# A change to a kernel

A Trainium2 kernel in Tile. Each change is traced through the code before it is run; then its result is given, and at the end why.

## The inputs

From the reference program:

~~~python
D_MODEL = 2048
BATCH = 1
SEQ = 512
DEPTH = 2
GRID_W = 64
CTX_LEN = 256
HEAD_DIM = 128
N_GROUPS = 4
GROUP_HEADS = D_MODEL // (N_GROUPS * HEAD_DIM)
GROUP_WIDTH = GROUP_HEADS * HEAD_DIM
MIX_WIDTH = N_GROUPS * GROUP_WIDTH
KV_HEADS = 2
KV_WIDTH = KV_HEADS * HEAD_DIM
DIFF_DIM = HEAD_DIM // 2
WINDOW = 128
Q_BLOCK = 128
NA_WIN_H = 8
NA_WIN_W = 16
NA_COL_BLOCK = 16
NA_KEY_COLS = NA_COL_BLOCK + NA_WIN_W
ROPE_THETA = 10000.0
EPS = 1e-6
NEG_INF = -1e30
IN_SIZES = (GROUP_WIDTH, GROUP_WIDTH, GROUP_WIDTH,
            GROUP_WIDTH, KV_WIDTH, KV_WIDTH,
            GROUP_WIDTH, GROUP_WIDTH, GROUP_WIDTH,
            GROUP_WIDTH, KV_WIDTH, KV_WIDTH,
            MIX_WIDTH)
IN_WIDTH = sum(IN_SIZES)
kernel_name = 'hybrid_parallel_group_dit_block'
_drawn_inputs = setup_inputs
def setup_inputs(seed: int = 0) -> dict:
    key = jax.random.key(seed)
    ks = jax.random.split(key, 20)
    f32 = jnp.float32
    nrm = lambda k, shape: jax.random.normal(k, shape, f32)
    return {
        'x': nrm(ks[0], (BATCH, SEQ, D_MODEL)),
        'c': nrm(ks[1], (BATCH, D_MODEL)),
        'ctx': nrm(ks[2], (BATCH, CTX_LEN, D_MODEL)),
        'c_ctx': nrm(ks[3], (D_MODEL,)),
        'w_mod': nrm(ks[4], (DEPTH, D_MODEL, 3 * D_MODEL)) * (0.5 * D_MODEL ** -0.5),
        'b_mod': nrm(ks[5], (DEPTH, 3 * D_MODEL)) * 0.02,
        'pre_norm_g': 1.0 + 0.02 * nrm(ks[6], (DEPTH, D_MODEL)),
        'w_in': nrm(ks[7], (DEPTH, D_MODEL, IN_WIDTH)) * D_MODEL ** -0.5,
        'diff_lambda_q1': nrm(ks[8], (DEPTH, DIFF_DIM)) * 0.1,
        'diff_lambda_k1': nrm(ks[9], (DEPTH, DIFF_DIM)) * 0.1,
        'diff_lambda_q2': nrm(ks[10], (DEPTH, DIFF_DIM)) * 0.1,
        'diff_lambda_k2': nrm(ks[11], (DEPTH, DIFF_DIM)) * 0.1,
        'diff_subln_g': 1.0 + 0.02 * nrm(ks[12], (DEPTH, HEAD_DIM)),
        'win_sink': nrm(ks[13], (DEPTH, GROUP_HEADS)) * 0.5,
        'na_rpb': nrm(ks[14], (DEPTH, GROUP_HEADS, 2 * NA_WIN_H - 1, 2 * NA_WIN_W - 1)) * 0.1,
        'qk_q_norm_g': 1.0 + 0.02 * nrm(ks[15], (DEPTH, HEAD_DIM)),
        'qk_k_norm_g': 1.0 + 0.02 * nrm(ks[16], (DEPTH, HEAD_DIM)),
        'w_out': nrm(ks[17], (DEPTH, MIX_WIDTH, D_MODEL)) * MIX_WIDTH ** -0.5,
        'post_norm_g': 1.0 + 0.02 * nrm(ks[18], (DEPTH, D_MODEL)),
    }
def setup_inputs(seed=0):
    import zlib
    import numpy as np
    out = dict(_drawn_inputs(seed))
    spreads = {}
    factors = {'pre_norm_g': 5.307,
     'diff_lambda_q1': 5.529,
     'diff_lambda_k1': 4.15,
     'diff_lambda_q2': 3.84,
     'diff_lambda_k2': 5.176,
     'diff_subln_g': 8.0,
     'win_sink': 8.0,
     'na_rpb': 8.0,
     'qk_q_norm_g': 8.0,
     'qk_k_norm_g': 8.0,
     'post_norm_g': 6.616}
    for name, (base, spread) in spreads.items():
        noise = np.random.default_rng([zlib.crc32(name.encode()), seed]).standard_normal(out[name].shape)
        drawn = base * np.exp(spread * noise) if base else spread * noise
        out[name] = __import__('jax').numpy.asarray(drawn.astype(out[name].dtype))
    for name, factor in factors.items():
        out[name] = (out[name] * factor).astype(out[name].dtype)
    return out
~~~

## The kernel

This version passes the check below. Parts that the changes do not touch are left out, as marked.

~~~python
import math
from contextlib import ExitStack
from itertools import zip_longest
import numpy as np
import concourse.bass as bass
import concourse.tile as tile
from concourse import mybir
F32 = mybir.dt.float32
F32R = mybir.dt.float32r
I32 = mybir.dt.int32
AF = mybir.ActivationFunctionType
ALU = mybir.AluOpType
AX = mybir.AxisListType.X
PSUM = bass.MemoryType.PSUM
P = 128
D = 2048
KT = 16
SEQ = 512
CTX = 256
TOK = SEQ + CTX
NT = SEQ // P
NC = CTX // P
DEPTH = 2
EPS = 1e-6
HSC = 128 ** -0.5
ASC = 64 ** -0.5
QA, KA, VA = 0, 4, 8
QB, KB, VB = 12, 16, 18
QC, KC, VC = 20, 24, 28
QD, KD, VD = 32, 36, 38
GATE = 40
HT = 384
ORDER = (1, 6, 2, 5, 7, 3, 4)
START = (1, 2, 6, 5, 7, 3, 4)
CHAIN = {1: 0, 2: 0, 6: 1, 5: 1, 3: 1, 7: 2, 4: 2}
FIRST, LAST = (1, 6, 7), (2, 3, 4)
RAWS = 6
def column(t):
    return (t // 2, (t % 2) * P) if t < NT else (t - NT, 2 * P)
def lat_of(x):
    return x[:, :, 0:2 * P]
def ctx_of(x):
    return x[:, :, 2 * P:HT]
class Lent:
    TAGS = {"mraw": ("wr", RAWS), "macc": ("wsum", 2)}
    def __init__(self, kernel):
        self.k = kernel
    def tile(self, shape, dtype, tag, bufs, name):
        if tag not in self.TAGS:
            return self.k.x3()
        tag, bufs = self.TAGS[tag]
        return self.k.wp.tile(shape, dtype, tag=tag, bufs=bufs, name=name)
def fit(ap, like):
    return ap.rearrange("p (h t) -> p h t", h=like.shape[1]) if len(like.shape) == 3 else ap
class Kernel:
    def __init__(self, tc, a):
        self.tc, self.nc, self.a = tc, tc.nc, a
    def later(self, n, fn):
        self.delayed.append([n, fn])
    def tick(self):
        due = [d for d in self.delayed if d[0] <= 0]
        self.delayed = [d for d in self.delayed if d[0] > 0]
        for d in self.delayed:
            d[0] -= 1
        for d in due:
            d[1]()
    def flush(self):
        while self.delayed:
            self.tick()
    def drive(self, slots, *sides):
        sides = [[x if isinstance(x, tuple) else (1, x) for x in side] for side in sides]
        total = [sum(w for w, _ in side) for side in sides]
        done, pos = [0] * len(sides), [0] * len(sides)
        for i, fn in enumerate(slots):
            fn()
            self.tick()
            for j, side in enumerate(sides):
                while done[j] < len(side) and (pos[j] * len(slots) < total[j] * (i + 1) or i == len(slots) - 1):
                    w, step = side[done[j]]
                    step()
# ... lines 81 to 89 stand in the diff
        self.lq.append((g, 0, (kind, key)))
        self.wq.append((kind, g, key))
    def weights_ahead(self):
        while self.wsplit < len(self.wq) and self.wsplit <= self.wpos + self.look:
            kind, g, key = self.wq[self.wsplit]
            if kind == "og" and not self.og_open:
                break
            if not (self.split_product(g, key) if kind == "st" else self.split_one(kind, g, key)):
                break
            self.wsplit += 1
        while self.load_one():
            pass
    def need(self, g, i):
        while i not in g:
            if not self.load_one():
                return False
        return True
    def retire(self, g, i):
        del g[i]
        self.live -= 1
    def new_pair(self):
        hi = self.wp.tile([P, 512], F32R, tag="wh", bufs=4, name="wh")
# ... lines 112 to 138 stand in the diff
                    self.sums(other)
        return True
    def split_one(self, kind, g, key):
        if not self.need(g, 0):
            return False
        raw = g[0]
        if kind == "og":
            l, s, k = key
            hi, lo = self.og[s, k] = self.og_tiles(s, k)
        else:
            hi, lo = self.new_pair()
        self.split(hi, lo, raw)
        self.retire(g, 0)
        return True
    def load_one(self):
        nc, a = self.nc, self.a
        if self.live >= self.raws or self.wload >= len(self.lq):
            return False
        g, i, (kind, key) = self.lq[self.wload]
        if kind == "og" and key not in self.stored:
# ... lines 159 to 166 stand in the diff
        else:
            l, s, k = key
            w0, w = ((0, SEQ), (SEQ, CTX))[s]
            raw = raw[:, 0:w]
            nc.sync.dma_start(raw, self.ogd[l, k, :, w0:w0 + w])
        g[i] = raw
        self.live += 1
        self.wload += 1
        return True
    def weight(self):
        self.weights_ahead()
        while self.wq[self.wpos][0] == "og":
            self.wpos += 1
            self.weights_ahead()
        w = self.ws.pop(self.wpos)
        self.wpos += 1
        return w
    def operand(self, n):
        o = (n - 1) * 8 * HT
        return [self.arena[:, o + i * 4 * HT:o + (i + 1) * 4 * HT].rearrange("p (j t) -> p j t", j=4) for i in (0, 1)]
    def og_tiles(self, s, k):
        n = self.order.index(k)
        o, w = (n * 1024, SEQ) if s == 0 else (n * 1024, CTX)
        if s and (n < 9 or n == KT - 1):
            o = KT * 1024 + min(n, 9) * 512
        return self.arena[:, o:o + w], self.arena[:, o + w:o + 2 * w]
    def bank(self, i, w=512):
        return self.ps[:, i, 0:w]
    def tbank(self):
        self.tb = (self.tb + 1) % len(self.tbanks)
        return self.ps[:, self.tbanks[self.tb], :]
    def small(self, shape):
        w = 1
        for s in shape[1:]:
            w *= s
        assert w <= 8
        t = self.sp.tile([P, 8], F32, tag="small", bufs=16, name="small")
        return t[:, :w]
    def split_to(self, dst, sl, src, scale=None):
        self.split(fit(dst["h"][:, sl], src), fit(dst["l"][:, sl], src), src, scale)
        dst["ready"] = dst.get("ready", 0) + sl.stop - sl.start
    def split_subs(self, dst, sl, src, scale=None):
        V, A = self.nc.vector, self.nc.scalar
        a, b = slice(0, 64), slice(64, P)
        def at(t, r):
            return fit(t[r, sl], src)
        if "d" not in dst:
            for t, r, o in ((dst["h"], a, b), (dst["l"], b, a)):
                A.activation(at(t, r), src[r], AF.Copy)
                V.tensor_sub(at(t, o), src[r], at(t, r).bitcast(F32))
        else:
            for t, lo, r, o in ((dst["h"], dst["l"], a, b), (dst["d"], dst["m"], b, a)):
                A.activation(at(t, r), src[r], AF.Copy, scale=scale)
                V.scalar_tensor_tensor(at(lo, r), src[r], scale, at(t, r).bitcast(F32), op0=ALU.mult, op1=ALU.subtract)
                A.activation(at(t, o), src[r], AF.Copy, scale=scale)
                A.activation(at(lo, o), at(lo, r).bitcast(F32), AF.Copy)
        dst["ready"] = dst.get("ready", 0) + sl.stop - sl.start
    def split(self, hi, lo, src, scale=None):
        nc = self.nc
        if scale is None:
            nc.scalar.activation(hi, src, AF.Copy)
            nc.vector.tensor_sub(lo, src, hi.bitcast(F32))
        else:
            nc.scalar.activation(hi, src, AF.Copy, scale=scale)
            nc.vector.scalar_tensor_tensor(lo, src, scale, hi.bitcast(F32), op0=ALU.mult, op1=ALU.subtract)
    def mm3(self, out, lh, ll, rh, rl, start, stop, parts=False):
        mm = self.nc.tensor.matmul
        mm(out, lh, rh, start=start, stop=False, skip_group_check=parts)
        mm(out, lh, rl, start=False, stop=False, skip_group_check=parts)
        return mm(out, ll, rh, start=False, stop=stop, skip_group_check=parts)
    def run(self):
        tc, nc, a = self.tc, self.nc, self.a
        with ExitStack() as es:
            base = self.base = es.enter_context(tc.tile_pool(name="base", bufs=1))
            self.wp = es.enter_context(tc.tile_pool(name="wp", bufs=1))
            self.cp = es.enter_context(tc.tile_pool(name="cp", bufs=1))
            self.sp = es.enter_context(tc.tile_pool(name="sp", bufs=1))
            self.dp = es.enter_context(tc.tile_pool(name="dp", bufs=1, space=bass.MemoryType.DRAM))
            psp = es.enter_context(tc.tile_pool(name="psp", bufs=1, space=PSUM))
            self.ps = psp.tile([P, 8, 512], F32, name="ps")
            self.delayed = []
            self.wq, self.lq, self.ws = [], [], {}
            self.wpos = self.wsplit = self.wload = self.live = 0
            self.og, self.stored = {}, set()
            self.raws, self.og_open, self.anchors = RAWS, False, [None, None]
# ... lines 252 to 285 left out
    def plan(self):
        self.units = []
        for kind, q0, k0, v0, g0 in (("A", QA, KA, VA, 0), ("D", QD, KD, VD, 12), ("B", QB, KB, VB, 4), ("C", QC, KC, VC, 8)):
            for h in range(4):
                kv = h if kind in "AC" else h // 2
                pairs = [(("k", k0 + kv), ("v", v0 + kv))] if kind in "AC" or h % 2 == 0 else []
                self.units.append((kind, h, g0 + h, pairs + [(("q", q0 + h), ("g", GATE + g0 + h))]))
        self.order = [u[2] for u in self.units]
        for l in range(DEPTH):
            pairs = [p for u in self.units for p in u[3]]
            for i, ((_, b1), (_, b2)) in enumerate(pairs):
                self.push_pair(l, 0, b1, b2, ORDER if i else START)
# ... lines 298 to 308 left out
    def mod_columns(self, l, kind, c4, ps):
# ... lines 310 to 312 left out
        ns = ps.shape[2]
        if kind == 2:
            t = self.small([P, ns, 4])
            cols = t.rearrange("p (s j) -> p s j", s=ns)
            for s in range(ns):
                nc.vector.tensor_add(cols[:, s], ps[:, :, s], bcol)
# ... lines 319 to 327 left out
        for s in range(ns):
            if kind == 0:
                nc.vector.tensor_add(self.mB[:, l, s, k], ps[:, :, s], bcol)
                continue
            t = self.small([P, 4])
            nc.vector.tensor_add(t, ps[:, :, s], bcol)
            nc.vector.scalar_tensor_tensor(self.mA[:, l, s, k], t, 1.0, self.preg[:, l, k], op0=ALU.add, op1=ALU.mult)
    def mod_steps(self, jobs):
# ... lines 336 to 345 left out
        def step(i):
# ... lines 347 to 354 left out
            raw = raws.pop(i)
            for acc, s in zip(accs[j], streams):
                col = self.sc[:, k, s:s + 1]
                if k == 0:
                    nc.vector.tensor_scalar(acc, raw, col, None, op0=ALU.mult)
                else:
                    nc.vector.scalar_tensor_tensor(acc, raw, col, acc, op0=ALU.mult, op1=ALU.add)
        out = []
        for i, (j, k) in enumerate(seq):
            out.append(lambda i=i: step(i))
# ... lines 365 to 367 left out
    def mod_finish(self, job, accs, fold=True):
        nc = self.nc
        l, kind, c4, streams = job
        ns = len(streams)
        if not fold or ns == 1:
            ps = self.tbank()
            for j in range(4):
                for i in range(ns):
                    nc.tensor.matmul(ps[:, ns * j + i:ns * j + i + 1], accs[i][:, j * P:(j + 1) * P], self.ones[:, 0:1], start=True, stop=True)
            self.mod_columns(l, kind, c4, ps[:, 0:4 * ns].rearrange("p (j s) -> p j s", s=ns))
# ... lines 378 to 385 left out
        def sums():
            ps = self.tbank()
            for j in range(4):
                nc.tensor.matmul(ps[:, ns * j:ns * j + ns], t[:, j * P:(j + 1) * P], col, start=True, stop=True)
            self.mod_columns(l, kind, c4, ps[:, 0:4 * ns].rearrange("p (j s) -> p j s", s=ns))
        self.later(2, sums)
    def heads_setup(self):
        nc, a, base = self.nc, self.a, self.base
        self.nlam = base.tile([P, DEPTH], F32, name="nlam")
        self.subg = base.tile([P, DEPTH], F32, name="subg")
        self.qg = base.tile([P, DEPTH], F32, name="qg")
        self.kg = base.tile([P, DEPTH], F32, name="kg")
        self.sink = base.tile([P, DEPTH, 8], F32, name="sink")
        nc.sync.dma_start(self.subg, a["subg"])
        nc.sync.dma_start(self.qg, a["qg"])
        nc.sync.dma_start(self.kg, a["kg"])
        nc.sync.dma_start(self.sink[:, :, 0:4], a["sink"].partition_broadcast(P))
        nc.vector.tensor_scalar(self.sink[:, :, 4:8], self.sink[:, :, 0:4], -1.0, None, op0=ALU.mult)
        with self.tc.tile_pool(name="lam", bufs=1, reuse_waits="tile") as lp:
            lt = lp.tile([P, 4, DEPTH, 64], F32, name="lt")
            pr = lp.tile([P, 2, DEPTH, 64], F32, name="pr")
            sm = lp.tile([P, 2, DEPTH], F32, name="sm")
            nc.sync.dma_start(lt, a["lam"].partition_broadcast(P))
            for i in range(2):
                nc.vector.tensor_mul(pr[:, i], lt[:, 2 * i], lt[:, 2 * i + 1])
            nc.vector.reduce_sum(sm, pr, axis=AX)
            nc.scalar.activation(sm, sm, AF.Exp)
            nc.vector.tensor_sub(self.nlam, sm[:, 1], sm[:, 0])
        for l in range(DEPTH):
            li = 0.8 - 0.6 * math.exp(-0.3 * l)
            nc.vector.tensor_scalar(self.nlam[:, l:l + 1], self.nlam[:, l:l + 1], li, None, op0=ALU.subtract)
            nc.vector.tensor_scalar(self.subg[:, l:l + 1], self.subg[:, l:l + 1], 0.5 * (1.0 - li), None, op0=ALU.mult)
    def rsqrt(self, r, x, then=None):
        V = self.nc.vector
        u = self.small(r.shape)
        def newton():
            V.tensor_mul(u, r, r)
            V.scalar_tensor_tensor(u, u, -0.5, x, op0=ALU.mult, op1=ALU.mult)
            V.scalar_tensor_tensor(r, u, 1.5, r, op0=ALU.add, op1=ALU.mult)
        V.tensor_scalar(r.bitcast(I32), x.bitcast(I32), 1, None, op0=ALU.logical_shift_right)
        V.tensor_scalar(r.bitcast(I32), r.bitcast(I32), -1.0, 1597463007.0, op0=ALU.mult, op1=ALU.add)
        if then is None:
            for _ in range(3):
                newton()
        else:
            for n in range(3):
                self.later(n, newton)
            self.later(2, then)
    def rstd_of(self, out, ss, n, eps=EPS, then=None):
        x = self.small(out.shape)
        self.nc.vector.tensor_scalar(x, ss, 1.0 / n, eps, op0=ALU.mult, op1=ALU.add)
        self.rsqrt(out, x, then)
    def context_n(self, k, tiles, t):
        nc = self.nc
        for i, ht in enumerate(tiles):
            nc.tensor.transpose(t[:, i * P:(i + 1) * P], ht[:, k * P:(k + 1) * P], self.ident)
        cn = self.op.tile([P, CTX], F32, tag="cn", bufs=3, name="cn")
        nc.scalar.activation(cn, t, AF.Copy)
        nc.sync.dma_start(self.cnd[k], cn)
    def token_n(self, l, k, tiles, n, t):
        nc = self.nc
        nc.sync.dma_start(ctx_of(n), self.cnd[k].rearrange("p (h t) -> p h t", h=2))
        for i, ht in enumerate(tiles):
            nc.tensor.transpose(t[:, i * P:(i + 1) * P], ht[:, k * P:(k + 1) * P], self.ident)
        for s, view, src in ((0, lat_of(n), fit(t, n)), (1, ctx_of(n), ctx_of(n))):
            nc.scalar.activation(view, src, AF.Identity, scale=self.mA[:, l, s, k:k + 1], bias=self.mB[:, l, s, k:k + 1])
    def token_half(self, l, k, tiles, h, n, t):
        nc = self.nc
        nc.sync.dma_start(n[:, 2 * P:HT], self.cnd[k, :, h * P:(h + 1) * P])
        for i in range(2):
            nc.tensor.transpose(t[:, i * P:(i + 1) * P], tiles[2 * h + i][:, k * P:(k + 1) * P], self.ident)
        for s, view, src in ((0, n[:, 0:2 * P], t[:, 0:2 * P]), (1, n[:, 2 * P:HT], n[:, 2 * P:HT])):
            nc.scalar.activation(view, src, AF.Identity, scale=self.mA[:, l, s, k:k + 1], bias=self.mB[:, l, s, k:k + 1])
    def token_sums(self, ns, ts, what):
        add = self.nc.vector
        def step(j):
            (b11, b12), (b21, b22) = ns[j], ns[4 + j]
            x, y = ts[j]
            if what == 1:
                add.tensor_sub(x, b12, b11)
                add.tensor_sub(y, b22, x)
# ... lines 467 to 473 stand in the diff
        def step(j):
            if n in (1, 2, 3):
# ... lines 476 to 482 stand in the diff
        out[6] += self.token_sums(ns, ts, 4)
        out[5] += self.token_sums(ns, ts, 3)
        return out
    def plain(self, j):
        o = j * 2 * TOK
        return [[self.arena[:, o + i * TOK + a:o + i * TOK + b] for i in (0, 1)] for a, b in ((0, SEQ), (SEQ, TOK))]
    def second(self, ns):
        def step(j):
            for (hi, lo), src in zip(self.plain(j), (lat_of(ns[j]), ctx_of(ns[j]))):
                self.split(fit(hi, src), fit(lo, src), src)
        return {n: [lambda j=j: step(j) for j in (2 * n - 2, 2 * n - 1)] for n in (1, 2, 3, 4)}
    def prologue(self):
        tc, nc, a = self.tc, self.nc, self.a
        self.stage = ExitStack()
        ph = self.ph = self.mp = self.stage.enter_context(tc.tile_pool(name="ph0", bufs=1, reuse_waits="tile"))
        raws, xs = {}, []
        seq = [(c4, kind, kk) for c4 in range(2) for kk in range(8) for kind in (1, 0)]
        self.np = 0
        def load(upto):
            while self.np < min(upto, len(seq)):
                c4, kind, kk = seq[self.np]
                raw = raws[seq[self.np]] = ph.tile([P, 2, 512], F32, tag="mr", bufs=5, name="mr")
                col0 = kind * D + c4 * 512
                nc.sync.dma_start(raw, a["w_mod"][0, kk * 256:(kk + 1) * 256, col0:col0 + 512].rearrange("(k p) c -> p k c", p=P))
                self.np += 1
        def load_x(k):
            x = ph.tile([P, 2, HT], F32, tag="x", bufs=KT, name="x")
            nc.sync.dma_start(lat_of(x), a["xt"][k, :, 0:SEQ].rearrange("p (h t) -> p h t", h=2))
            nc.sync.dma_start(ctx_of(x), a["xt"][k, :, SEQ:TOK].rearrange("p (h t) -> p h t", h=2))
            xs.append(x)
        load(4)
        tot = self.cp.tile([P, 2, HT], F32, tag="c", bufs=4, name="tot")
        def squares(k):
            if k == 0:
                nc.scalar.activation(tot, xs[k], AF.Square)
                return
            sq = self.cp.tile([P, 2, HT], F32, tag="c", bufs=4, name="sq")
            nc.scalar.activation(sq, xs[k], AF.Square)
            nc.vector.tensor_add(tot, tot, sq)
        def mods(c4, kk):
            for kind in (1, 0):
                for k in (2 * kk, 2 * kk + 1):
                    raw = raws[c4, kind, kk][:, k % 2]
                    nc.tensor.matmul(self.ps[0:2, 2 * c4 + 1 - kind, :], self.sc[:, k, :], raw, start=k == 0, stop=k == KT - 1)
            load(self.np + 2)
        def columns(c4):
            for kind in (1, 0):
                row = ph.tile([P, 512], F32, tag="mraw", bufs=3, name="row")[0:2]
                nc.scalar.activation(row, self.ps[0:2, 2 * c4 + 1 - kind, :], AF.Copy)
                ps = self.tbank()
                for j in range(4):
                    nc.tensor.transpose(ps[:, 2 * j:2 * j + 2], row[:, j * P:(j + 1) * P], self.ident[0:2, 0:2])
                self.mod_columns(0, kind, c4, ps[:, 0:8].rearrange("p (j s) -> p j s", s=2))
        def normalise():
            ss = self.bank(7, NT + NC)
            for h in range(2):
                for i in range(3):
                    nc.tensor.matmul(ss[:, 3 * h + i:3 * h + i + 1], tot[:, h, i * P:(i + 1) * P], self.ones[:, 0:1], start=True, stop=True)
            rs = self.sp.tile([P, NT + NC], F32, tag="prs", name="prs")
            self.rstd_of(rs, ss, D)
            out = []
            for h in range(2):
                dg = self.diag(rs[:, 3 * h:3 * h + 3], HT, lambda: ph.tile([P, 512], F32, tag="mraw", bufs=3, name="dg"))
                out.append(self.bcast(dg, self.bank((4, 7)[h])))
            return out
        def xhat(k):
            for h in range(2):
                nc.vector.tensor_mul(xs[k][:, h], xs[k][:, h], scales[h])
        def modulate(k):
            for s, view in enumerate((lat_of(xs[k]), ctx_of(xs[k]))):
                nc.scalar.activation(view, view, AF.Identity, scale=self.mA[:, 0, s, k:k + 1], bias=self.mB[:, 0, s, k:k + 1])
        self.tbanks, self.tb = [5, 6], 0
        for k in range(KT):
            load_x(k)
            squares(k)
            if k % 2:
                mods(0, k // 2)
        columns(0)
        scales = normalise()
        for kk in range(8):
            mods(1, kk)
            xhat(kk)
            if kk < 4:
                modulate(kk)
        columns(1)
        for k in range(4, 8):
            modulate(k)
        ns = [[x[:, 0], x[:, 1]] for x in xs[:8]]
        pairs = [ph.tile([P, 2, 512], F32, tag="mr", bufs=5, name="tt") for _ in range(4)]
        ts = [[t[:, 0, 0:HT], t[:, 1, 0:HT]] for t in pairs]
        for fn in self.token_sums(ns, ts, 1):
            fn()
        self.first, self.rest = self.reloads(ns, ts), []
        self.ns2 = xs[8:]
        late = [lambda k=k: xhat(k) for k in range(8, KT)]
        late += self.mod_steps([(0, kind, c, (0, 1)) for c in (2, 3) for kind in (1, 0)]) + [lambda: None] * 8
        late += [lambda k=k: modulate(k) for k in range(8, KT)]
        self.late = late + self.mod_steps([(1, 1, 3, (0, 1))])
    def next_layer(self, l, tiles, tail):
        op = self.op
        rows = [op.tile([P, D], F32, tag="h", bufs=4, name="n") for _ in range(2)]
        ns = [[rows[k // 5][:, k % 5 * HT:(k % 5 + 1) * HT]] for k in range(8)]
        first = [lambda k=k: self.token_half(l, k, tiles, 0, ns[k][0], self.bank(1 + k % 2)) for k in range(8)]
        for a, b in zip_longest(tail, [None] * 8 + first):
            for fn in (a, b):
                if fn is not None:
                    fn()
        more = [op.tile([P, D], F32, tag="h", bufs=4, name="n") for _ in range(2)]
        for k in range(8):
            ns[k].append(more[k // 5][:, k % 5 * HT:(k % 5 + 1) * HT])
        ts = [t[:, o * HT:(o + 1) * HT] for t in (rows[1], more[1]) for o in (3, 4)]
        ts += [op.tile([P, 512], F32, tag="gp", bufs=3, name="tt")[:, 0:HT] for _ in range(3)]
        ts.append(op.tile([P, HT], F32, tag="tt", name="tt"))
        ts = [ts[2 * j:2 * j + 2] for j in range(4)]
        self.rest = []
        for j in range(4):
            self.rest += [lambda k=k: self.token_half(l, k, tiles, 1, ns[k][1], self.bank((7, 3)[k // 4])) for k in (j, 4 + j)]
            self.rest.append(self.token_sums(ns, ts, 1)[j])
        self.first = self.reloads(ns, ts)
        self.ns2 = []
        def begin():
            t = [op.tile([P, D], F32, tag="h", bufs=4, name="n") for _ in range(4)]
            self.ns2 += [t[i // 2][:, (i % 2) * 2 * HT:(i % 2 + 1) * 2 * HT].rearrange("p (h t) -> p h t", h=2) for i in range(8)]
        late = self.mod_steps([(l, 0, 3, (0, 1))]) + [lambda: None] * 8 + [begin]
        self.late = late + [lambda i=i: self.token_n(l, 8 + i, tiles, self.ns2[i], self.bank((3, 4)[i % 2])) for i in range(8)]
    def pair_slots(self, l, n, i, order, hooks=None):
        nc = self.nc
        blocks = self.units[n][3][i]
        wide = l < DEPTH - 1 or blocks[0][0] == "k"
        w = HT if wide else 2 * P
        before, after = hooks or ({}, {})
        r = {}
        def slot(m, half):
            if half == 0:
                for fn in before.get(m, ()):
                    fn()
                r["w"] = self.weight()
            hi, lo = r["w"]
            th, tl = self.operand(m)
            out = self.bank(CHAIN[m], w)
            for j in (2 * half, 2 * half + 1):
                js = slice(j * P, (j + 1) * P)
                self.anchors[1] = self.mm3(out, hi[:, js], lo[:, js], th[:, j, 0:w], tl[:, j, 0:w], m in FIRST and j == 0, m in LAST and j == 3, True)
            if half:
                read(m, out)
                for fn in after.get(m, ()):
                    fn()
        def read(m, ps):
            V = nc.vector
            if m == 1:
                r["c"] = [self.cp.tile([P, 2, HT], F32, tag="c", bufs=4, name="c")[:, :, 0:w] for _ in blocks]
                r["s"] = self.cp.tile([P, HT], F32, tag="s", bufs=1, name="s")[:, 0:w]
                nc.scalar.activation(r["s"], ps, AF.Copy)
                return
            c1, c2 = r["c"]
            if m == 2:
# ... lines 639 to 645 stand in the diff
        return [lambda m=m, half=half: slot(m, half) for m in order for half in range(2)]
    def hold(self):
        if self.to_hold:
            l, b, w = self.to_hold.pop(0)
            c = self.cp.tile([P, 2, HT], F32, tag="c", bufs=4, name="c")[:, :, 0:w]
            self.nc.sync.dma_start(c, self.part[l, b, :, :, 0:w])
            self.held.append(c)
    def block_slots(self, l, n, what, b):
        with_ctx = l < DEPTH - 1 or what in "kv"
        done = self.take[n, what]
        r = {}
        def slot(c, j):
            if c == 0 and j == 0:
                self.lb ^= 1
                r["c"] = self.held.pop(0)
                self.hold()
            if j == 0:
                self.cur = self.weight()
            hi, lo = self.cur
            k = 4 * c + j
            js = slice(j * P, (j + 1) * P)
            (th, tl), _ = self.plain(k)
            self.mm3(self.bank(self.lb), hi[:, js], lo[:, js], th, tl, k == 0, k == 7)
            if k == 7:
                lat = lat_of(r["c"])
                self.nc.vector.tensor_add(lat, fit(self.bank(self.lb), lat), lat)
                done(r["c"], False)
            if j == 0:
                self.ctx_steps()
            if j == 3:
                self.pend = (hi, lo, c, r["c"], done) if with_ctx else None
        return [lambda c=c, j=j: slot(c, j) for c in range(2) for j in range(4)]
    def ctx_steps(self):
        if self.pend is None:
            return
        hi, lo, c, tile_c, done = self.pend
        out = self.bank(2, CTX)
        for j in range(4):
            k = 4 * c + j
            js = slice(j * P, (j + 1) * P)
            _, (th, tl) = self.plain(k)
            self.mm3(out, hi[:, js], lo[:, js], th, tl, k == 0, k == 7)
        if c == 1:
            ctx = ctx_of(tile_c)
            self.nc.vector.tensor_add(ctx, fit(out, ctx), ctx)
            done(tile_c, True)
    def x3(self):
        return self.ap.tile([P, SEQ], F32, tag="x3", bufs=3, name="x3")
    def pair(self, tag):
        return (self.ap.tile([P, TOK], F32R, tag=tag + "h", bufs=2, name=tag + "h"),
                self.ap.tile([P, TOK], F32R, tag=tag + "l", bufs=2, name=tag + "l"))
    def rope(self, x, sub, then):
        nc = self.nc
        t = self.ap.tile([P, 2, 512], F32, tag="rt", name="rt")
        cos, sin = self.cst[:, 0:512], self.cst[:, 512:1024]
        t1, t2 = t[:, 0], t[:, 1]
        hw = 32 if sub else 64
        pieces = [(o, i) for s in range(0, P, 2 * hw) for o, i in ((s, s + hw), (s + hw, s))]
        def turn(ps):
            for o, i in ps:
                nc.vector.tensor_mul(fit(t2[o:o + hw], x), x[i:i + hw], fit(sin[i:i + hw], x))
        def end():
            nc.vector.tensor_add(t1, t1, t2)
            self.later(2, lambda: then(t1))
        nc.vector.tensor_mul(fit(t1, x), x, fit(cos, x))
        n = 0
        for p in range(0, len(pieces), 2):
            self.later(n, lambda p=p: turn(pieces[p:p + 1]))
            self.later(n + 1, lambda p=p: turn(pieces[p + 1:p + 2]))
            n += 2
        self.later(n - 1, end)
    def perm(self, ap):
        return ap.rearrange("p (r b c) -> p r b c", r=8, b=4)
    def permb(self, ap):
        return ap.rearrange("p (b r c) -> p r b c", r=8, b=4)
    def qk_block(self, l, b, kind, is_q, dst):
        nc = self.nc
        with_ctx = l < DEPTH - 1 or not is_q
        ls, cs = slice(0, SEQ), slice(SEQ, TOK)
        sc = ((ASC if kind == "A" else HSC) if is_q else None)
# ... lines 726 to 731 left out
        def put(sl, src):
            (self.split_subs if kind == "A" else self.split_to)(dst, sl, src, sc)
# ... lines 734 to 749 left out
        def norm_part(c, sl, part):
# ... lines 751 to 763 left out
            def sums():
# ... lines 765 to 780 left out
            self.later(4, sums)
        return done
    def permuted(self, x, scale=1.0):
        out = self.x3()[:, 0:SEQ]
        for h in range(2):
            src = x[:, h].rearrange("p (r b c) -> p r b c", r=4, b=4)
            self.nc.scalar.activation(self.permb(out)[:, 4 * h:4 * h + 4], src, AF.Copy, scale=scale)
        return out
    def diag(self, cols, w, tile=None):
        nc, n = self.nc, w // P
        c = self.sp.tile([P, 2, 4], F32R, tag="dcol", bufs=4, name="dcol")
        self.split(c[:, 0, 0:n], c[:, 1, 0:n], cols)
        out = []
        for i in range(2):
# ... lines 795 to 797 left out
            out.append(dg)
        return out
    def bcast(self, dg, bank=None):
        bc = (self.tbank() if bank is None else bank)[:, 0:dg[0].shape[1]]
# ... lines 802 to 804 left out
    def v_block(self, l, b, kind, dst):
        nc = self.nc
        def done(c, ctx):
# ... lines 808 to 810 left out
            def turn(tiles):
                t = self.tbank()
                for i, n in enumerate(tiles):
                    h, o = column(n)
                    src = xp[:, n * P:(n + 1) * P] if xp is not None else c[:, h, o:o + P]
                    nc.tensor.transpose(t[:, i * P:(i + 1) * P], src, self.ident)
# ... lines 817 to 819 left out
    def g_block(self, l, b, dst):
        nc = self.nc
        def done(c, ctx):
# ... lines 823 to 827 left out
            nc.vector.scalar_tensor_tensor(g, g, 1.0, view, op0=ALU.add, op1=ALU.mult)
        return done
    def scores(self, q, k, t, band, sub=None):
        assert k["ready"] == TOK and q["ready"] >= (SEQ if t < NT else TOK)
        S = self.ps[:, 3:5, :].rearrange("p b c -> p (b c)")
        qs = slice(t * P, (t + 1) * P)
        def product(out, ks):
            if sub is None:
# ... lines 836 to 840 left out
        if band is not None:
            lo, hi = band
            product(S[:, 512 - (hi - lo) * P:512], slice(lo * P, hi * P))
# ... lines 844 to 848 left out
        return self.ap.tile([P, TOK], F32, tag="P", bufs=5, name="P")[:, 0:w]
    def softmax_steps(self, l, h, kind, st, t, band):
        nc = self.nc
        nb = 0 if band is None else (band[1] - band[0]) * P
        w = nb + CTX
        a0 = 512 - nb
        def sub(s):
# ... lines 856 to 858 left out
            Pt = st["P", t, s] = self.ptile(w)
            sums = st["sums"]
            nc.scalar.activation(Pt, S[:, a0:a0 + w], AF.Exp, bias=nm, scale=1.0, accum_out=sums[:, t, s:s + 1])
        def sub_end():
            sums = st["sums"]
            f = self.small([P, 1])
            nc.vector.reciprocal(f, sums[:, t, 1:2])
            nc.vector.scalar_tensor_tensor(f, f, sums[:, t, 0:1], self.nlam[:, l:l + 1], op0=ALU.mult, op1=ALU.mult)
            P0 = st["P", t] = st["P", t, 0]
            nc.vector.scalar_tensor_tensor(P0, st["P", t, 1], f, P0, op0=ALU.mult, op1=ALU.add)
        def whole():
            S = self.scores(st["q"], st["k"], t, band)
            sv = S[:, a0:a0 + w]
            if kind == "B" and band is not None:
# ... lines 873 to 881 left out
            elif kind == "C" and band is not None:
# ... lines 883 to 893 left out
            Pt = st["P", t] = self.ptile(w)
# ... lines 895 to 899 left out
        def whole_end():
            sm, Pt = st["sm", t], st["P", t]
            if kind == "B":
                nc.vector.tensor_scalar(sm, sm, st["es", t], 2.0, op0=ALU.add, op1=ALU.mult)
# ... lines 904 to 910 left out
    def value_steps(self, l, kind, st, tiles, bands):
# ... lines 912 to 917 left out
        def turn(kb):
# ... lines 919 to 921 left out
            for i, t in enumerate(use):
                nb = 0 if bands[t] is None else bands[t][1] - bands[t][0]
                c = (nb + kb - NT if kb >= NT else kb - bands[t][0]) * P
                nc.tensor.transpose(T[:, i * P:(i + 1) * P], st["P", t][:, c:c + P], self.ident)
            ph = self.ap.tile([P, 512], F32R, tag="PTh", bufs=2, name="PTh")[:, 0:w]
            pl = self.ap.tile([P, 512], F32R, tag="PTl", bufs=2, name="PTl")[:, 0:w]
            self.split(ph, pl, T[:, 0:w])
# ... lines 929 to 955 left out
        def sub_sums():
# ... lines 957 to 962 left out
            s0 = st["sums"][:, t0:t0 + nq, 0]
            nc.vector.scalar_tensor_tensor(u, s0, EPS, s0, op0=ALU.mult, op1=ALU.mult)
            nc.vector.scalar_tensor_tensor(u, ss, 1.0 / P, u, op0=ALU.mult, op1=ALU.add)
# ... lines 966 to 975 left out
    def head_steps(self, l, kind, h, gh, st):
# ... lines 977 to 984 left out
        if kind == "A":
            def first():
                st["sums"] = self.sp.tile([P, 6, 2], F32, tag="sums", bufs=3, name="sums")
            steps.append(first)
# ... lines 989 to 999 left out
        if kind == "C" and h < 3:
            steps.append((0, lambda: self.na_bias(l, h + 1)))
# ... lines 1002 to 1011 left out
        def finish():
            if gh == self.order[-1]:
                g = st["g"]["g"]
                for s, w0, w in ((0, 0, SEQ), (1, SEQ, CTX))[:2 if ctxq else 1]:
                    hi, lo = self.og[s, gh] = self.og_tiles(s, gh)
                    self.split(hi, lo, g[:, w0:w0 + w])
# ... lines 1018 to 1020 left out
            self.stored.add((l, 0, gh))
            self.stored.add((l, 1, gh))
        if kind == "A":
            st["end"] = end
        else:
            steps.append(finish)
        return steps
    def load_cst(self, name):
        self.cst = self.ap.tile([P, 1024], F32, tag="cst", name="cst")
        self.nc.sync.dma_start(self.cst.rearrange("p (i t) -> p i t", i=2), self.a[name].rearrange("i p t -> p i t"))
    def na_bias(self, l, h):
        nc, a = self.nc, self.a
        raw = self.x3()[:, 0:384].rearrange("p (r c) -> p r c", r=8)
        bias = self.cst = self.ap.tile([P, 1024], F32, tag="cst", name="cst")
        nc.sync.dma_start(bias[:, 0:896], a["cmask"])
        for r in range(8):
            nc.sync.dma_start(raw[r * 16:(r + 1) * 16], a["rpb"][l, h, :, 7 - r:15 - r, :])
        for o, b0, b1 in ((0, 0, 3), (384, 1, 3), (640, 0, 2)):
            n = b1 - b0
            dst = bias[:, o:o + n * P].rearrange("p (b r c) -> p b r c", b=n, r=8)
            src = raw.rearrange("p r (b c) -> p b r c", b=3)[:, b0:b1]
            nc.gpsimd.tensor_add(dst, dst, src)
    def unit_blocks(self, l, n, sts):
        kind, h, gh, pairs = self.units[n]
        st = sts[n] = {}
        if kind in "DB" and h % 2:
# ... lines 1047 to 1056 left out
    def layer(self, l):
        tc, nc, a = self.tc, self.nc, self.a
        pairs = [(n, i) for n, u in enumerate(self.units) for i in range(len(u[3]))]
        self.tbanks, self.tb = [5, 6], 0
        f = self.first
        before = {1: f[1] + f[2], 6: self.rest + f[6] + f[5], 5: f[7], 7: f[3], 3: f[4]}
        again = self.second(self.ns2)
        slots = []
        for p in pairs:
            hooks = (before, {}) if p == pairs[0] else ({}, again) if p == pairs[-1] else None
            slots.append(self.pair_slots(l, *p, START if p == pairs[0] else ORDER, hooks))
# ... lines 1068 to 1070 left out
        anchors = [i.ins for i in self.anchors]
        def behind(fn):
            with tc.issue_after(anchors[0]), tc.issue_after(anchors[1]):
# ... lines 1074 to 1085 left out
        self.held, self.lb, self.pend = [], 0, None
# ... lines 1087 to 1094 left out
        for n, (kind, h, gh, prs) in enumerate(self.units):
# ... lines 1096 to 1104 left out
            while steps and done < goal:
                now.append(steps.pop(0))
# ... lines 1107 to 1123 left out
    def out_phase(self, l):
# ... lines 1125 to 1130 left out
        def round_slots(s, ntok, cs, done=None, early=False):
# ... lines 1132 to 1157 left out
            slots = [lambda n=n, c=c: slot(n, c) for n in range(KT if done is None else KT - gs) for c in cs]
            if done is not None:
                slots.append(lambda: finish(cs[0], KT - gs, done))
            return slots, accs, gps
        def open_pass(s, ntok):
# ... lines 1163 to 1165 left out
            src = (a["x"] if l == 0 else self.h1) if s == 0 else a["ctx"]
            def load(i, c):
                cs = slice(c * 512, (c + 1) * 512)
                nc.sync.dma_start(hs[i][:, cs], src[i * P:(i + 1) * P, cs])
# ... lines 1170 to 1177 left out
        def tail(s, tiles, bufs, xeng):
# ... lines 1179 to 1181 left out
            for nm in ("s1", "rs", "s2", "r2"):
                r[nm] = self.sp.tile([P, 4], F32, tag="t" + nm, bufs=5, name=nm)[:, t0:t1]
            def start():
                nc.vector.reduce_sum(r["s1"], ss[:, t0:t1, :], axis=AX)
                self.rstd_of(r["rs"], r["s1"], D)
            sq = self.sp.tile([P, 4, 4], F32, tag="tsq", bufs=5, name="sq")
            def resid(i, c):
# ... lines 1189 to 1192 left out
                else:
                    nc.vector.scalar_tensor_tensor(hs[i][:, cs], zs[i][:, cs], r["rs"][:, i - t0:i - t0 + 1], hs[i][:, cs], op0=ALU.mult, op1=ALU.add)
# ... lines 1195 to 1200 left out
            def second():
                nc.vector.reduce_sum(r["s2"], sq[:, t0:t1, :], axis=AX)
                self.rstd_of(r["r2"], r["s2"], D)
            def xhat(i, c):
                cs = slice(c * 512, (c + 1) * 512)
                if xeng(i, c) is nc.scalar:
# ... lines 1207 to 1214 left out
        slots, accs, gps = round_slots(s, ntok, cs, early=True)
# ... lines 1216 to 1222 left out
        bufs, loads = open_pass(s, ntok)
# ... lines 1224 to 1236 left out
        slots, done = [], []
# ... lines 1238 to 1241 left out
        for r in rounds:
            def done(tiles):
                evac(tiles, (3,), *state["acc"], state["bufs"])
                todo = tail(0, tiles, state["bufs"], xeng)
# ... lines 1246 to 1252 left out
            if r == 3:
                state["acc"] = accs, gps
                slots.append(rs)
                continue
            end = rs[-1]
            def close(end=end, r=r, accs=accs, gps=gps):
                end()
                if state["bufs"] is None:
# ... lines 1261 to 1263 left out
            slots.append(rs[:-1] + [close])
# ... lines 1265 to 1290 left out
def _cmask():
    out = []
    c = np.arange(P) % 16
    for cb, b0, b1 in ((1, 0, 3), (0, 1, 3), (3, 0, 2)):
        qcol = cb * 16 + c
        st = np.clip(qcol - 8, 0, 48)
        key = np.arange((b1 - b0) * P)
        kcol = (cb - 1 + b0 + key // P) * 16 + key % 16
        ok = (kcol[None] >= st[:, None]) & (kcol[None] < st[:, None] + 16)
        out.append(np.where(ok, 0.0, -1e30))
    return np.concatenate(out, axis=1).astype(np.float32)
def _layout(i):
# ... lines 1303 to 1305 left out
    return {
# ... lines 1307 to 1313 left out
        "w_in": c(f["w_in"].reshape(DEPTH, KT, P, 56, P).transpose(0, 3, 2, 1, 4)),
# ... lines 1315 to 1342 left out
~~~

## The check

Each version is built for the chip and then run in the instruction-level simulator with its race detector on. The run must end, and the outputs must be finite and agree with the reference within bounds. A version can fail by a data race, a semaphore race, a deadlock, NaN or inf, wrong values, a read of memory that it has not written, or a refusal by the build. The simulator fills memory that was never written with NaN and refuses most reads of bytes that still belong to an earlier tile. Tile gives a tile its slot at its first write; tiles of one tag take their slots in the order in which the code first writes them, while other ready work may be reordered; a deadlock over slots is found when the kernel is built.

## Change 1, to the kernel above

~~~diff
--- before.py
+++ after.py
@@ -81,9 +81,9 @@
                     pos[j] += w
                     done[j] += 1
     def push_pair(self, l, s, b1, b2, order):
-        g = {"sums": False}
-        for i, (b, c) in enumerate(((b1, 2 * s), (b2, 2 * s), (b2, 2 * s + 1), (b1, 2 * s + 1))):
-            self.lq.append((g, i, ("in", (l, b, c))))
+        g = {"sums": False, "keys": [(l, b1, 2 * s), (l, b2, 2 * s), (l, b2, 2 * s + 1), (l, b1, 2 * s + 1)]}
+        for i, key in enumerate(g["keys"]):
+            self.lq.append((g, i, ("in", key)))
         self.wq += [("st", g, n) for n in order]
     def push_one(self, kind, key):
         g = {}
@@ -112,27 +112,38 @@
         lo = self.wp.tile([P, 512], F32R, tag="wl", bufs=4, name="wl")
         self.ws[self.wsplit] = hi, lo
         return hi, lo
+    def quarter(self, key):
+        l, b, c = key
+        return self.a["w_in"][l, b, :, 4 * c:4 * c + 4, :].rearrange("p k c -> p (k c)")
+    def add_quarter(self, t, key):
+        self.nc.gpsimd.dma_start(t, self.quarter(key), accum_op=ALU.add)
+    def first_sum(self, g):
+        if "s1" not in g:
+            g["s1"] = self.wp.tile([P, 512], F32, tag="wsum", bufs=2, name="s1")
+            self.nc.sync.dma_start(g["s1"], self.quarter(g["keys"][1]))
+            self.add_quarter(g["s1"], g["keys"][2])
     def sums(self, g):
         if g["sums"] or not all(self.need(g, i) for i in range(3)):
             return g["sums"]
-        add = self.nc.vector
-        g["s1"] = self.wp.tile([P, 512], F32, tag="wsum", bufs=2, name="s1")
+        self.first_sum(g)
         g["s2"] = self.wp.tile([P, 512], F32, tag="wsum", bufs=2, name="s2")
-        add.tensor_add(g["s1"], g[1], g[2])
-        add.tensor_sub(g["s2"], g["s1"], g[0])
-        add.tensor_sub(g[1], g[0], g[1])
+        self.nc.vector.tensor_add(g["s2"], g["s1"], g[0])
         g["sums"] = True
         return True
     def split_product(self, g, n):
         if not all(self.need(g, i) for i in {1: (0,), 2: (3,)}.get(n, ())) or not self.sums(g):
             return False
-        src = {1: 0, 6: "s2", 2: 3, 5: "s1", 7: 1, 3: 3, 4: 2}[n]
+        src = {1: 0, 6: "s2", 2: 3, 5: "s1", 7: 1, 3: "s2", 4: 2}[n]
         hi, lo = self.new_pair()
         self.split(hi, lo, g[src])
-        if n == 2:
-            self.nc.vector.tensor_sub(g[3], g[3], g["s2"])
+        if n == 6:
+            self.add_quarter(g["s2"], g["keys"][3])
         elif src in (0, 1, 2, 3):
             self.retire(g, src)
+        if n == 5:
+            for kind, other, m in self.wq[self.wsplit + 4:self.wsplit + 5]:
+                if kind == "st":
+                    self.first_sum(other)
         if n == 3:
             for kind, other, m in self.wq[self.wsplit + 2:self.wsplit + 3]:
                 if kind == "st":
@@ -159,8 +170,9 @@
             return False
         raw = self.wp.tile([P, 512], F32, tag="wr", bufs=RAWS, name="wr")
         if kind == "in":
-            l, b, c = key
-            nc.sync.dma_start(raw, a["w_in"][l, b, :, 4 * c:4 * c + 4, :].rearrange("p k c -> p (k c)"))
+            nc.sync.dma_start(raw, self.quarter(key))
+            if i == 1:
+                self.add_quarter(raw, g["keys"][0])
         elif kind == "out":
             l, k, c = key
             nc.sync.dma_start(raw, a["w_out"][l, k * P:(k + 1) * P, c * 512:(c + 1) * 512])
@@ -467,7 +479,7 @@
             elif what == 4:
                 add.tensor_sub(y, b21, y)
             else:
-                add.tensor_sub(x, b22, b12)
+                add.tensor_sub(x, b12, b22)
         return [lambda j=j: step(j) for j in range(4)]
     def reload(self, n, ns, ts):
         hi, lo = self.operand(n)
@@ -476,7 +488,7 @@
                 src = ns[j + (0 if n == 1 else 4)][int(n == 3)]
             else:
                 src = ts[j][{5: 0, 7: 0, 6: 1, 4: 1}[n]]
-            self.split(hi[:, j], lo[:, j], src)
+            self.split(hi[:, j], lo[:, j], src, -1.0 if n == 3 else None)
         return [lambda j=j: step(j) for j in range(4)]
     def reloads(self, ns, ts):
         out = {n: self.reload(n, ns, ts) for n in ORDER}
@@ -639,7 +651,11 @@
                 nc.scalar.activation(c1[:, 0], ps, AF.Copy)
             else:
                 c = {6: c2[:, 0], 4: c2[:, 0], 5: c2[:, 1], 7: c2[:, 1], 3: c1[:, 1]}[m]
-                self.anchors[0] = V.tensor_add(c, ps, c if m in (7, 4) else r["s"])
+                if m in (7, 4):
+                    self.anchors[0] = V.tensor_add(c, ps, c)
+                else:
+                    x, y = (r["s"], ps) if m == 3 else (ps, r["s"])
+                    self.anchors[0] = V.tensor_sub(c, x, y)
             if m in (3, 4):
                 c, (_, b) = (c1, blocks[0]) if m == 3 else (c2, blocks[1])
                 nc.sync.dma_start(self.part[l, b, :, :, 0:w], c)
~~~

### Trace

1. The diff, hunk by hunk.
- `push_pair`: stores four `(l, b, c)` keys in `g["keys"]`, queued in the same order as before.
- New `quarter`, `add_quarter` (a GpSimd-queue DMA with `accum_op=ALU.add`) and `first_sum`, which fills an `s1` tile of tag "wsum" (2 slots).
- `sums`: s1 now comes from DMA, s2 = s1 + g[0], and the in-place update of g[1] is gone.
- `split_product`: product 3 reads "s2"; raw 3 retires at n == 2; n == 6 adds quarter 3 into s2; n == 5 prefetches the next group's s1.
- `load_one`: raw 1 gets quarter 0 added by DMA (tag "wr", 6 slots).
- `token_sums`: the third sum is reversed to b12 − b22.
- `reload`: product 3's operand is split with scale −1.0.
- `read`: products 6, 5 and 3 subtract, using PSUM banks 0 to 2 as before.

2. Are the names and indices consistent? Key order is W0 = (b1, 2s), W1 = (b2, 2s), W2 = (b2, 2s+1), W3 = (b1, 2s+1). `quarter` unpacks `l, b, c` and slices `4 * c:4 * c + 4`, so the source is [128, 512] fp32, matching the [P, 512] tiles. A group from `push_one` has no "keys", but it queues index 0, so `if i == 1` never touches it. The other branches of `load_one` unpack their own keys. These indices are consistent.

3. Weight values. s1 = `keys[1]` plus `keys[2]` = W1+W2. `tensor_add(g["s2"], g["s1"], g[0])` gives W0+W1+W2. Raw 1 becomes W1+W0. After product 6, s2 becomes S+W3, with S = W0+W1+W2. Seven sources: 1: W0; 6: S; 2: W3; 5: W1+W2; 7: W0+W1; 3: S+W3; 4: W2.

4. Token values. Step 1 sets T1 = b12−b11 and T2 = b22−T1. Operands: 1: b11; 2: b21; 5: T1; 6: T2; 4: b21−T2; 7: b12−b22; 3: −b22. The sums for 4 and 3 are appended to `out[6]` and `out[5]`, after the reloads that consume the old y and x. The new x uses only b12 and b22, so the overwrite does not lose an input.

5. Do the signs still give the four quarters? `CHAIN` accumulates P1, P1+P2 in bank 0; P6, P6+P5, P6+P5+P3 in bank 1; P7, P7+P4 in bank 2.
- m = 2: W0·b11 + W3·b21, right.
- m = 3: `r["s"] - ps` = P1−P6−P5−P3 = W0·b11 − S(b22−T1) − (W1+W2)T1 + (S+W3)b22 = W0·b11 + W0·T1 + W3·b22 = W0·b12 + W3·b22, right.
- m = 5 then 7: P6+P5−P1+P7 = S·b22 − W0·T1 − W0·b11 + (W0+W1)(b12−b22) = W1·b12 + W2·b22, right.
- m = 6 then 4: P6−P1+P7+P4 = (W0+W1)T2 + W2·b21 − W0·b11 + (W0+W1)(b12−b22) = W1·b11 + W2·b21, right.

The suspicion of a lost sign, natural because W0's sign flips in both sums, is answered by the algebra. Both orders place 6 before 5 before 3, and 7 before 4.

6. Is product 6 split before W3 enters s2? `self.split(hi, lo, g[src])` is traced before `self.add_quarter(g["s2"], g["keys"][3])`. The accumulate writes the tile that ACT and DVE have just read, so a tracked write-after-read wait stands between them. Product 3's split then reads after that write. In START, 2 precedes 6, yet quarter 3 comes from HBM rather than g[3], so retiring g[3] at n == 2 takes nothing away.

7. DMA ordering. The Trainium skill warns that an accumulating DMA reads its destination and writes it later, and that an earlier DMA to the same bytes must be waited for by semaphore; queue placement is no order. Here `nc.sync.dma_start(raw, ...)` and the accumulate both name the same tile, as do both writes of s1, so Tile's write-after-write tracking supplies the wait. Each tile receives exactly one accumulate: s1, s2 and raw 1. No two accumulates share a tile. The readers (product 7, the s2 add, products 5 and 3) come later in trace order and wait on the last writer.

8. Is the accumulate legal? The same skill page puts accumulation on SWDGE only, and `nc.gpsimd.dma_start` is that path. Source and destination are both fp32, 2 KiB per partition, 512 elements, and in HBM and SBUF. No PSUM is involved. No repeated destination element occurs.

9. Slots of "wsum". Trip one: s1 and s2 of pair 0 take the two slots. At n == 5, index 3 in both orders, `self.wsplit + 4` is the next group's first entry. That group's s1 needs a slot; pair 0's s1 was last read by product 5's split, traced just before, so a slot falls free. At n == 3, index 5, `self.wsplit + 2` names the same group; its s2 needs pair 0's s2 slot, last read by product 3's split just above. A middle pair repeats this. After the last pair, a non-"st" entry would be skipped by the kind test. The "s1" guard prevents a second tile. `Lent`'s "macc" shares this tag; where it is used is left out, but the prefetch only happens between consecutive pairs, two products earlier than the older one.

10. Slots of "wr". Retires are 0 at n = 1, 3 at n = 2, 1 at n = 7, 2 at n = 4: four loads, four retires. Product 3's source is a string, so it deletes nothing twice. `live` stays at most 6 and a load follows the releasing split in code. g[0] is retired only after `sums` has run, as the `or not self.sums(g)` test runs first.

11. Can the queues form a cycle? A GpSimd accumulate waits on a sync load, a DVE add or a split, all traced before it. Sync loads wait on splits traced earlier. The GpSimd adds in `na_bias` wait on their own loads. Each of these edges points backwards in the code, so no loop forms among them.

12. The remaining operands. `tensor_sub(c, x, y)` has one PSUM input and one SBUF input in either order, with the old shapes. r["s"] is still alive at m = 3, its last read. The split with scale uses the already existing `scalar_tensor_tensor` form on [P, 384] views; −1.0 is exact. Anchors are still instructions, and the last one is m = 4's add. No pool grows, so no space sum is needed.

13. Weighing: no printed line yields a fault. The riskiest new access is the accumulate into s2 between products 6 and 3, closed by the split traced before it and the tracked read after. What remains is the build's and simulator's handling of the accumulating DMA. The forecast is that the version should pass.

Verdict before the run: it passes the check (chance of passing: 84 in 100).

### Result

The version passed the check. It also gave the right result on a Trainium2 chip.

## Why change 1 passed

A near version deadlocked:

~~~text
DeadlockException: Deadlock detected!
Tile cst_10734 (needed by I-10735, InstDMACopy from kernel.py::1052) is waiting for a slot of tag 'cst' (without tag= or offset=, a tile's tag is its name) of pool 'att0' (bufs=1); all of that tag's slots are held by cst_7009.
Tile macc_7932 (needed by I-7934, InstTensorScalarPtr from kernel.py::372) is waiting for a slot of tag 'wsum' of pool 'wp' (bufs=2); all of that tag's slots are held by macc_7931, s1_4784.
[cut]
~~~

From that version to this one:

~~~diff
--- before.py
+++ after.py
@@ -142,8 +142,7 @@
             self.retire(g, src)
         if n == 5:
-            for kind, other, m in self.wq[self.wsplit + 1:]:
-                if kind == "st" and other is not g:
+            for kind, other, m in self.wq[self.wsplit + 4:self.wsplit + 5]:
+                if kind == "st":
                     self.first_sum(other)
-                    break
         if n == 3:
             for kind, other, m in self.wq[self.wsplit + 2:self.wsplit + 3]:
~~~

The place most likely to break is the early `first_sum(other)` at `n == 5`, because `Lent` puts the modulation accumulators in the same tag: `"macc": ("wsum", 2)`. A job with streams (0, 1) needs both slots for its two accumulators.

In both orders product 5 is at index 3 of seven, so `self.wq[self.wsplit + 4:self.wsplit + 5]` holds exactly the entry after product 4. With the test `kind == "st"`, s1 is taken early only when the next pair follows directly, and it reuses the slot just freed by product 5's split.

The near version scanned `self.wq[self.wsplit + 1:]` up to the first "st" entry of another pair, however far ahead. At product 5 of a layer's last pair it likely found the next layer's first pair, and took a slot that stays held until that pair's product 5. The message shows the held slot: `macc_7932` waits for 'wsum', held by `macc_7931` and `s1_4784`. The wait for `cst` is likely a consequence; the message is cut.

The deciding rule comes from the message and the code: a tile waits until a slot of its tag is free, so a tile must not hold one of the shared tag's two slots when another user needs both and the tile's last reader waits behind that user. The near version gave no program, so nothing of it reached a chip.

The trace in hindsight. Step 9 decided it: it counted the two slots, named `Lent`'s "macc" as a sharer, and saw that the prefetch happens only "between consecutive pairs".

Two wordings are false. Step 5: "W0's sign flips in both sums". It flips in s2, but raw 1 went from `g[0] - g[1]` to W1+W0, where W1's sign changes; the algebra before it recounts correctly. Step 1 says products 6, 5 and 3 use "banks 0 to 2"; `CHAIN` puts all three in bank 1.

Step 9's non-"st" entry after the last pair rests on left-out queue lines, as does macc's use. The pass settles the slot doubt and the accumulating DMA's acceptance; the chip run gave the right result too.

To carry over. When a tile is prefetched into a tag shared with other users, check how far ahead the lookahead can reach, and which tiles need that tag's slots before the prefetched tile's last reader.
